# A change to a kernel

A Trainium2 kernel in raw Bass. Each change is traced through the code before it is run; then its result is given, and at the end why.

## The inputs

From the reference program:

~~~python
D_MODEL = 1024
BATCH = 1
SEQ = 128
DEPTH = 2
DEC_BATCH = 1
DEC_SEQ = 128
PAST_LEN = 128
GRID_W = 64
GLA_HEADS = 4
GLA_DK = 64
GLA_DV = 128
GLA_KEY = GLA_HEADS * GLA_DK
GLA_VAL = GLA_HEADS * GLA_DV
GLA_GATE_RANK = 16
GLA_GATE_NORM = 16.0
GLA_CHUNK = 64
CONV_CH = 256
CONV_WIDTH = 31
NA_HEADS = 4
NA_HD = 64
NA_DIM = NA_HEADS * NA_HD
NA_WIN_ROWS = 8
NA_WIN_COLS = 16
NA_QBLOCK = 16
NA_KBLOCK = NA_QBLOCK + NA_WIN_COLS
MIX_WIDTH = GLA_VAL + CONV_CH + NA_DIM
IN_SPLITS = (GLA_KEY, GLA_KEY, GLA_VAL, GLA_VAL, 2 * GLA_GATE_RANK, 2 * CONV_CH, NA_DIM, NA_DIM, NA_DIM)
IN_WIDTH = 2 * GLA_KEY + 2 * GLA_VAL + 2 * GLA_GATE_RANK + 2 * CONV_CH + 3 * NA_DIM
N_EXPERTS = 64
TOP_K = 8
N_GROUPS = 8
TOPK_GROUPS = 4
EXPERT_DIM = 256
SHARED_DIM = 256
ROUTED_SCALE = 2.5
MOE_BLOCK = 128
EPS = 1e-6
kernel_name = 'hybrid_gla_conv_natten_moe_diffusion_step'
~~~

The reference program's inputs, by name, type and shape:

~~~text
x_prompt: float32 [1, 128, 1024]
x_sample: float32 [1, 128, 1024]
state_gla: float32 [1, 2, 2, 4, 64, 128]
cache_na_k: float32 [1, 2, 4, 128, 64]
cache_na_v: float32 [1, 2, 4, 128, 64]
c: float32 [1, 1024]
c_ctx: float32 [1024]
w_ada: float32 [2, 1024, 6144]
b_ada: float32 [2, 6144]
norm_mix: float32 [2, 1024]
norm_ffn: float32 [2, 1024]
w_in: float32 [2, 1024, 2848]
gla_w_gate: float32 [2, 2, 16, 256]
gla_b_gate: float32 [2, 2, 256]
gla_out_norm: float32 [2, 128]
conv_dw: float32 [2, 31, 256]
conv_dw_b: float32 [2, 256]
conv_ln_g: float32 [2, 256]
conv_ln_b: float32 [2, 256]
conv_pw: float32 [2, 256, 256]
na_q_norm: float32 [2, 64]
na_k_norm: float32 [2, 64]
na_rpb: float32 [2, 4, 15, 31]
w_out: float32 [2, 1024, 1024]
router_w: float32 [2, 1024, 64]
router_bias: float32 [2, 64]
exp_w_gate: float32 [2, 64, 1024, 256]
exp_w_up: float32 [2, 64, 1024, 256]
exp_w_down: float32 [2, 64, 256, 1024]
sh_w_gate: float32 [2, 1024, 256]
sh_w_up: float32 [2, 1024, 256]
sh_w_down: float32 [2, 256, 1024]
~~~

## The kernel

This version passes the check below. Parts that the changes do not touch are left out, as marked.

~~~python
import concourse.bass as bass
from concourse import mybir
F32 = mybir.dt.float32
BF16 = mybir.dt.bfloat16
ALU = mybir.AluOpType
ACT = mybir.ActivationFunctionType
AX = mybir.AxisListType
P = 128
D = 1024
KT = D // P
DEPTH = 2
STREAMS = 2
HEADS = 4
DK = 64
DV = 128
PAIRS = HEADS // 2
RANK = 16
CONV_CH = 256
TAPS = 31
HALO = TAPS // 2
GRID_W = 64
WIN_ROWS = 8
WIN_COLS = 16
RPB_COLS = 2 * WIN_COLS - 1
RPB_HEAD = (2 * WIN_ROWS - 1) * RPB_COLS
IN_WIDTH = 2848
EXPERTS = 64
GROUPS = 8
PER_GROUP = EXPERTS // GROUPS
TOP_K = 8
TOP_GROUPS = 4
FF = 256
ROUTED_SCALE = 2.5
EPS = 1e-6
LEVELS = 7
NEVER = -1e30
SLOTS = 4
SLOT = 3 * KT * FF
ADA_CHUNKS = 12
ADA_FIRST = 4
IN_CHUNKS = [(1536, 544), (0, 512), (512, 512), (2080, 768), (1024, 512)]
OUT_CHUNKS = 2
PRE_SLOTS = 3
C_ADA = len(IN_CHUNKS)
C_OUT = C_ADA + ADA_CHUNKS
C_SH = C_OUT + OUT_CHUNKS
PRE = C_SH + 1
ADA_LATER = ADA_CHUNKS - ADA_FIRST
ADA_EARLY = 5
ADA_GLA = 9
UNITS_IN = [(0, 0, 2 * RANK, True, None)] + [(0, 2 * RANK + P * j, P, True, None) for j in range(4)]
# ... lines 52 to 55 left out
LAST_UNIT = [max(u for u, unit in enumerate(UNITS_IN) if unit[0] == c) for c in range(len(IN_CHUNKS))]
PROJ_BANKS = (2, 3, 6, 7)
STORES = 4
TILE = 32
WIDTHS = [(4,), (1, 1, 1, 1), (2, 2), (3, 1), (2, 2), (1, 1, 1, 1), (3, 1), (2, 2), (2, 2), (1, 1, 1, 1),
          (3, 1), (2, 2), (2, 2), (1, 1, 1, 1), (3, 1), (2, 2), (2, 2), (3, 1), (1, 1, 1, 1), (2, 2), (3, 1),
          (2, 1, 1), (2, 2), (3, 1), (2, 2), (1, 1, 1, 1)]
PASSES = len(WIDTHS)
WIDE = [sum(ws.count(w) for ws in WIDTHS) for w in range(5)]
def placed():
    at = {w: sum(WIDE[w + 1:]) for w in range(1, 5)}
    experts = []
    for ws in WIDTHS:
        first = 0
        experts.append([])
        for w in ws:
            experts[-1].append((at[w], first, w))
            at[w] += 1
            first += w
    return experts
PLACED = placed()
LOADED = [(p, r) for p, experts in enumerate(PLACED) for r, first, w in experts]
EXPERT_PASS = [p for p, r in LOADED]
assert sorted(r for p, r in LOADED) == list(range(EXPERTS)) and all(sum(ws) == P // TILE for ws in WIDTHS)
LEFT_ROUNDS = 2
R_DW, R_DWB, R_LNG, R_LNB, R_ON, R_QN, R_KN, R_END = 0, 31, 32, 33, 34, 35, 36, 37
SIGNALS = """x_loaded c_loaded const_set const_step matrices c_sig c_step first_in0 first_in1
# ... lines 83 to 93 left out
def rpb_window(rpb, layer, head, half):
    flat = rpb.rearrange("l h r c -> l (h r c)")
    first = head * RPB_HEAD + (WIN_ROWS - 2 + half) * RPB_COLS + (WIN_COLS - 1) - (GRID_W - 1)
    row = flat[layer, first:first + 1]
    ap = [list(d) for d in row.ap]
    return bass.AP(row.tensor, row.offset, [[1, GRID_W], [RPB_COLS, 2], [1, GRID_W]])
def expert_slot(e):
    return (e + 2) % SLOTS
def build(nc, A):
    def sb(name, shape, dt=F32):
        return nc.alloc_sbuf_tensor(name, shape, dt)
    s = {name: nc.alloc_semaphore(name) for name in SIGNALS}
    ring = sb("ring", [P, SLOTS, SLOT])
# ... lines 107 to 150 left out
        def __init__(self, base):
            self.base, self.at = base, 0
        def take(self, n):
            self.at += n
            return self.base[:, self.at - n:self.at]
# ... lines 156 to 174 left out
    E = h[:, :, :].rearrange("p s (l n) -> p s l n", n=P)
    X = hT[:, :, :].rearrange("p k n -> p (k n)").rearrange("p (b l n) -> p b l n", b=2, n=P)
# ... lines 177 to 188 left out
    Y = hTf[:, 0:D]
    tmf = tm[:].rearrange("p l n -> p (l n)")
    G = [tmf[:, 128 * b:128 * (b + 1)].bitcast(BF16).rearrange("p (s n) -> p s n", s=STREAMS)
         for b in range(2)]
    S = tmf[:, 384:640].rearrange("p (s n) -> p s n", s=STREAMS)
# ... lines 194 to 211 left out
    order_i = naf[0:EXPERTS, 1348:1412].bitcast(mybir.dt.int32)
# ... lines 213 to 216 left out
    ps = nc.alloc_psum_tensor("ps", [P, 8, 512], F32)
    def bank(b, lo=0, hi=512):
        return ps[:, b, lo:hi]
    const_steps = [0]
    def step(ins):
        const_steps[0] += 1
        ins.then_inc(s["const_step"], 1)
    def steps_done(eng):
        eng.wait_ge(s["const_step"], const_steps[0])
    def keep(view, cond, fill, base, pattern, mult):
        step(nc.gpsimd.affine_select(out=view, in_=view, compare_op=cond, fill=fill, base=base,
                                     pattern=pattern, channel_multiplier=mult))
    def number(view, pattern, base=0, mult=0):
        step(nc.gpsimd.iota(view, pattern, base=base, channel_multiplier=mult,
                            allow_small_or_imprecise_dtypes=True))
    def halves(lv):
        w = P >> (lv + 1)
        return ([t[:, lv, :].rearrange("p (b a r) -> p b a r", a=2, r=w)[:, :, a, :]
                 for t in (mf, mb, maskf, maskb)] for a in range(2))
    def ada_product(w, out):
        for kt in range(KT):
            for c in range(4):
                last = nc.tensor.matmul(out[32 * c:32 * (c + 1), :], cs[:, kt, :], w[:, kt, P * c:P * (c + 1)],
                                        start=(kt == 0), stop=(kt == KT - 1))
        return last
    def ada_weights(slot):
        return ring[:, slot, 0:KT * 512].rearrange("p (k n) -> p k n", k=KT)
    def ada_columns(which, n):
        return A["w_ada"][which, :, 512 * n:512 * (n + 1)].rearrange("(p k) n -> p k n", k=KT)
    def load_bias(eng, which, lo, hi, sem):
        for c in range(4):
            eng.dma_start(ada[32 * c + 2:32 * c + 3, lo:hi, :],
                          A["b_ada"][bass.ds(which, 1), :].rearrange("l (n c m) -> l n c m", c=4, m=P)[:, lo:hi, c, :])\
               .then_inc(sem, 16)
    CONSTANTS = ((cs, 0.0), (ident, 0.0), (flip, 0.0), (pick, 0.0), (mf, 1.0), (mb, 1.0), (suf, 1.0), (maskf, 1.0),
# ... lines 252 to 255 left out
    with nc.Block() as block:
        @block.gpsimd
        def _(pool):
            number(wanted[:], [[1, LEFT_ROUNDS * P]])
            number(expert_no[:], [[0, EXPERTS]], mult=1)
            pool.wait_ge(s["const_set"], len(CONSTANTS))
            keep(ident[:], ALU.not_equal, 1.0, 0, [[-1, P]], 1)
            keep(flip[:], ALU.not_equal, 1.0, -(P - 1), [[1, P]], 1)
            for c in range(4):
                for st in range(STREAMS):
                    keep(pick[:, c, st, :], ALU.not_equal, 1.0, -(32 * c + st), [[0, P]], 1)
            keep(mf[:, LEVELS, :], ALU.is_ge, 0.0, 0, [[1, P]], -1)
            keep(mb[:, LEVELS, :], ALU.is_ge, 0.0, 0, [[-1, P]], 1)
            keep(suf[:, 0, :], ALU.is_ge, 0.0, -1, [[-1, P]], 1)
            keep(suf[:, 1, :], ALU.is_ge, 0.0, -1, [[1, P]], -1)
            step(nc.gpsimd.memset(maskf[:, LEVELS, :], 0.0))
            rows = [maskr[64 * half:64 * half + 64, :].rearrange("p (r k) -> p r k", k=GRID_W) for half in range(2)]
            for half in range(2):
                steps_done(pool)
                keep(rows[half][:, :, 0:48], ALU.is_ge, NEVER, -(GRID_W - 1 - 8), [[0, 2], [1, 48]], 1)
            steps_done(pool)
            keep(tri8[:], ALU.is_ge, 0.0, -1, [[1, GROUPS], [-1, GROUPS]], 0)
            steps_done(pool)
            for c in range(4):
                for st in range(STREAMS):
                    keep(pick[:, c, st, :], ALU.not_equal, 1.0, -(32 * c + 2), [[0, P]], 1)
            keep(maskf[:, LEVELS, :], ALU.not_equal, 2.0, 0, [[-1, P]], 1)
            for half in range(2):
                steps_done(pool)
                keep(rows[half][:, :, 16:64], ALU.is_ge, NEVER, GRID_W - 1 + 7 - 16, [[0, 2], [-1, 48]], -1)
            steps_done(pool)
        @block.sync
        def _(sp):
            sp.dma_start(craw[:, 0, 0, :], A["c_ctx"].rearrange("(p k) -> p k", k=KT)).then_inc(s["c_loaded"], 16)
            sp.dma_start(craw[:, 0, 1, :], A["c"][0].rearrange("(p k) -> p k", k=KT)).then_inc(s["c_loaded"], 16)
            for n in range(ADA_FIRST):
                sp.dma_start(ada_weights(n), ada_columns(0, n)).then_inc(first_in[n], 16)
            for st, name in ((0, "x_prompt"), (1, "x_sample")):
                sp.dma_start(x[:, st, :], A[name][0]).then_inc(s["x_loaded"], 16)
            sp.wait_ge(s["x_loaded"], 32)
        @block.tensor
        def _(pe):
            pe.wait_ge(s["c_step"], 1)
            for n in range(ADA_FIRST):
                pe.wait_ge(first_in[n], 16)
                ada_product(ada_weights(n), ps[:, n, 0:P]).then_inc(s["first_done"], 1)
        @block.scalar
        def _(act):
            act.wait_ge(s["c_loaded"], 32)
            nc.scalar.activation(craw[:, 1], craw[:, 0], ACT.Sigmoid).then_inc(s["c_sig"], 1)
            for n in range(ADA_FIRST):
                act.wait_ge(s["first_done"], n + 1)
                nc.scalar.copy(ada[:, n, :], ps[:, n, 0:P]).then_inc(s["first_kept"], 1)
            act.wait_ge(s["first_kept"], ADA_FIRST)
            load_bias(act, 0, 0, ADA_FIRST, s["first_bias"])
            act.wait_ge(s["first_bias"], 64)
        @block.vector
        def _(dve):
            for t, val in CONSTANTS:
                nc.vector.memset(t[:], val).then_inc(s["const_set"], 1)
            dve.wait_ge(s["c_sig"], 1)
            dve.wait_ge(s["const_set"], 1)
            nc.vector.tensor_tensor(cs[:, :, 0:2].rearrange("p k s -> p s k"), craw[:, 0], craw[:, 1],
                                    ALU.mult).then_inc(s["c_step"], 1)
    def dma_in(eng, out, in_, sem):
        eng.dma_start(out, in_).then_inc(sem, 16)
    def pre_slot(n):
        return n % PRE_SLOTS
    def pre_loaded(eng, n):
        eng.wait_ge(chunk_in[pre_slot(n)], 16 * (n // PRE_SLOTS + 1))
    def load_gate_up(eng, slot, weights, sem):
        for j, w in enumerate(weights):
            dma_in(eng, slot[:, KT * FF * j:KT * FF * (j + 1)].rearrange("p (k n) -> p k n", k=KT),
                   w.rearrange("(p k) n -> p k n", k=KT), sem)
    def load_down(eng, slot, w, sem):
        dma_in(eng, slot[:, 2 * KT * FF:SLOT].rearrange("p (j n) -> p j n", j=2),
               w.rearrange("(p j) n -> p j n", j=2), sem)
    def gate_up(slot, k):
        return slot[:, 0:2 * KT * FF].rearrange("p (a k n) -> p a k n", a=2, k=KT)[:, :, k, :]
    def down(slot, j, half):
        return slot[:, 2 * KT * FF:SLOT].rearrange("p (j n) -> p j n", j=2)[:, j, 512 * half:512 * (half + 1)]
    def chunk_used(eng, n):
        if n < C_ADA:
            eng.wait_ge(s["proj_done"], LAST_UNIT[n] + 1)
        elif n < C_OUT:
            eng.wait_ge(s["ada_done"], n - C_ADA + 1)
        elif n < C_SH:
            eng.wait_ge(s["mix_shown"], 2 * (n - C_OUT + 1))
        else:
            eng.wait_ge(s["sh_done"], STREAMS)
    chunk_in = [s["chunk_in0"], s["chunk_in1"], s["chunk_in2"]]
    gate_in = [s["gate_in0"], s["gate_in1"], s["gate_in2"], s["gate_in3"]]
    down_in = [s["down_in0"], s["down_in1"], s["down_in2"], s["down_in3"]]
    N_SMALL, N_VEC, N_ATTN = 18, 8, 2 * HEADS + 2
    layers = nc.Fori(0, DEPTH)
    layer = layers.__enter__()
    following = (layer + 1) % DEPTH
    with nc.Block() as block:
        @block.sync
        def _(sp):
            dma_in(sp, gbc[:], A["norm_mix"][bass.ds(layer, 1), :].partition_broadcast(P)[:, 0, :], s["norm_in"])
            for n in range(PRE):
                if n >= PRE_SLOTS:
                    chunk_used(sp, n - PRE_SLOTS)
                slot = ring[:, pre_slot(n), :]
                sem = chunk_in[pre_slot(n)]
                if C_ADA <= n < C_OUT:
                    m = n - C_ADA
                    dma_in(sp, ada_weights(pre_slot(n)), ada_columns(layer, ADA_FIRST + m) if m < ADA_LATER else
                           ada_columns(following, m - ADA_LATER), sem)
                elif n < C_ADA:
                    c0, cw = IN_CHUNKS[n]
                    dma_in(sp, slot[:, 0:KT * cw].rearrange("p (k n) -> p k n", k=KT),
                           A["w_in"][layer, :, c0:c0 + cw].rearrange("(p k) n -> p k n", k=KT), sem)
                elif n < C_SH:
                    c0 = 512 * (n - C_OUT)
                    dma_in(sp, slot[:, 0:KT * 512].rearrange("p (k n) -> p k n", k=KT),
                           A["w_out"][layer, :, c0:c0 + 512].rearrange("(k p) n -> p k n", p=P), sem)
                else:
                    load_gate_up(sp, slot, [A[w][layer] for w in ("sh_w_gate", "sh_w_up")], s["shared_in"])
                    load_down(sp, slot, A["sh_w_down"][layer], s["shared_in"])
                if n == 1:
                    for r0, r1, name in ((R_DW, R_DWB, "conv_dw"),):
                        dma_in(sp, vec[r0:r1, :], A[name][layer], s["small_in"])
                    for r, name in ((R_DWB, "conv_dw_b"), (R_LNG, "conv_ln_g"), (R_LNB, "conv_ln_b")):
                        dma_in(sp, vec[r:r + 1, :], A[name][bass.ds(layer, 1), :], s["small_in"])
                    dma_in(sp, vec[R_ON:R_ON + 1, 0:DV], A["gla_out_norm"][bass.ds(layer, 1), :], s["small_in"])
                    dma_in(sp, vec[R_ON:R_ON + 1, DV:2 * DV], A["gla_out_norm"][bass.ds(layer, 1), :], s["small_in"])
                    for r, name in ((R_QN, "na_q_norm"), (R_KN, "na_k_norm")):
                        for j in range(CONV_CH // DK):
                            dma_in(sp, vec[r:r + 1, DK * j:DK * (j + 1)], A[name][bass.ds(layer, 1), :], s["vec_in"])
                    dma_in(sp, gk[:], A["na_k_norm"][bass.ds(layer, 1), :].partition_broadcast(P)[:, 0, :], s["small_in"])
                    for dr in range(2):
                        dma_in(sp, wg[RANK * dr:RANK * (dr + 1), 256 * dr:256 * (dr + 1)],
                               A["gla_w_gate"][layer, dr], s["small_in"])
                        dma_in(sp, wg[32:33, 256 * dr:256 * (dr + 1)],
                               A["gla_b_gate"][layer, dr:dr + 1, :], s["small_in"])
                        for e in range(2):
                            dma_in(sp, s0[DK * e:DK * (e + 1), dr, e::2, :],
                                   A["state_gla"][0, layer, dr, e::2].rearrange("h d v -> d h v"), s["small_in"])
                    dma_in(sp, wpw[:], A["conv_pw"][layer].rearrange("(c p) n -> p c n", p=P), s["small_in"])
                    dma_in(sp, wr[:], A["router_w"][layer].rearrange("(p k) n -> p k n", k=KT), s["small_in"])
                    dma_in(sp, rbias[:], A["router_bias"][bass.ds(layer, 1), :].partition_broadcast(P)[:, 0, :], s["small_in"])
                if n == C_ADA - 1:
                    sp.wait_ge(s["h_ready"], STREAMS)
                    dma_in(sp, gbc[:], A["norm_ffn"][bass.ds(layer, 1), :].partition_broadcast(P)[:, 0, :], s["norm_in"])
                if n == PRE_SLOTS:
                    for half in range(2):
                        for hh in range(HEADS):
                            sp.dma_start(
                                biasr[64 * half:64 * (half + 1), hh, :].rearrange("p (r k) -> p r k", k=GRID_W),
                                rpb_window(A["na_rpb"], layer, hh, half)).then_inc(s["attn_in"], 16)
                    for a, name in enumerate(("cache_na_k", "cache_na_v")):
                        dma_in(sp, kvc[:, a, :].rearrange("p (h d) -> p h d", h=HEADS),
                               A[name][0, layer].rearrange("h t d -> t h d"), s["attn_in"])
            sp.wait_ge(s["order_ready"], 1)
            def gate_up_free(k):
                slot = expert_slot(k)
                if k >= SLOTS:
                    sp.wait_ge(s["gu_done"], EXPERT_PASS[k - SLOTS] + 1)
                elif slot < PRE_SLOTS:
                    chunk_used(sp, max(n for n in range(PRE) if pre_slot(n) == slot))
                else:
                    sp.wait_ge(s["st_kept"], 1)
                    sp.wait_ge(s["go_ready"], STREAMS)
                    sp.wait_ge(s["stored"], 16 * STORES * (layer + 1))
            for p in range(PASSES):
                wave = [k for k in range(EXPERTS) if EXPERT_PASS[k] == p]
                e = {}
                for k in wave:
                    r = LOADED[k][1]
                    e[k] = sp.value_load(order_i[0:1, r:r + 1], min_val=0, max_val=EXPERTS - 1)
                    gate_up_free(k)
                    load_gate_up(sp, ring[:, expert_slot(k), :],
                                 [A[w][layer, bass.ds(e[k], 1)][0] for w in ("exp_w_gate", "exp_w_up")],
                                 gate_in[expert_slot(k)])
                for k in wave:
                    if k >= SLOTS:
                        sp.wait_ge(s["Y_shown"], 2 * EXPERT_PASS[k - SLOTS] + 2)
                    load_down(sp, ring[:, expert_slot(k), :], A["exp_w_down"][layer, bass.ds(e[k], 1)][0],
                              down_in[expert_slot(k)])
        def rsqrt_dve(dve, link, k, ss, v, r0, t, r, scale):
            nc.vector.tensor_scalar(v, ss, scale, EPS, ALU.mult, ALU.add).then_inc(s["var_ready"], 1)
            dve.wait_ge(s["root_ready"], k + 1)
            link(nc.vector.tensor_tensor(t, r0, r0, ALU.mult))
            link(nc.vector.tensor_tensor(t, t, v, ALU.mult))
            link(nc.vector.tensor_scalar(t, t, -0.5, 1.5, ALU.mult, ALU.add))
            link(nc.vector.tensor_tensor(r, r0, t, ALU.mult))
        def rsqrt_act(act, link, k, v, r0):
            act.wait_ge(s["var_ready"], k + 1)
            link(nc.scalar.activation(r0, v, ACT.Ln))
            nc.scalar.activation(r0, r0, ACT.Exp, scale=-0.5).then_inc(s["root_ready"], 1)
        def numbers(k, part):
            at, n = ((0, 2), (20, 16), (10, 2), (100, 4), (120, 4), (140, 2))[k]
            return sm[:, at + n * part:at + n * (part + 1)]
        N_IN, N_QK, N_CONV, N_GLA, N_FFN = 0, 1, 2, 3, 5
        conv_mean = sm[:, 150:152]
        mx = sm[:, 152:160]
        p_sum = sm[:, 160:168]
        p_inv = sm[:, 168:176]
        def decayed(eng, tt, g):
            st, a, dr = g // 4, g // 2 % 2, g % 2
            eng.wait_ge(s["E_ready"], g + 1)
            if g >= 2:
                eng.wait_ge(s["pair_shown"], 2 * (g - 1))
            q_, k_ = (t[:, a, P * st:P * (st + 1)] for t in (qT, kT))
            for lv in range(LEVELS):
# ... lines 463 to 470 left out
        def ada_bank(m):
            return bank(m % 2 if m < ADA_EARLY else 4 + m % 2 if m < ADA_GLA else 5, 0, P)
        @block.tensor
        def _(pe):
            mm = nc.tensor.matmul
            def show(n, st, b):
                for c in range(4):
                    last = mm(bank(b, P * c, P * (c + 1)), pick[:, c, st, :], ada[:, n, :], start=True, stop=True)
                return last
            def modulation(k):
                for st in range(STREAMS):
                    for half in range(2):
                        show(6 * k + 2 + half, st, 4 * st + half)
                    for half in range(2):
                        last = show(6 * k + half, st, 4 * st + 2 + half)
                    last.then_inc(s["mod_shown"], 1)
            def turn_h(k):
                for st in range(STREAMS):
                    pe.wait_ge(s["h_ready"], STREAMS * k + st + 1)
                    ht = h[:, st, :].rearrange("t (p k) -> t k p", k=KT)
                    for kt in range(KT):
                        last = nc.tensor.transpose(bank(4 * st + kt // 4, P * (kt % 4), P * (kt % 4 + 1)),
                                                   ht[:, kt, :], ident[:])
                    last.then_inc(s["hT_shown"], 1)
            def ada_step(m):
                pre_loaded(pe, C_ADA + m)
                if m == 0:
                    pe.wait_ge(s["la_ready"], STREAMS)
                elif m == ADA_EARLY + 1:
                    pe.wait_ge(s["cat_conv"], 1)
                elif m > ADA_GLA:
                    pe.wait_ge(s["ada_kept"], m)
                elif m != ADA_EARLY and m > 1:
                    pe.wait_ge(s["ada_kept"], m - 1)
                ada_product(ada_weights(pre_slot(C_ADA + m)), ada_bank(m)).then_inc(s["ada_done"], 1)
            modulation(0)
            turn_h(0)
            pe.wait_ge(s["hT_ready"], STREAMS)
            for u, (c, c0, w, by_channel, st) in enumerate(UNITS_IN):
# ... lines 510 to 513 left out
                cw = IN_CHUNKS[c][1]
                wt = ring[:, pre_slot(c), 0:KT * cw].rearrange("p (k n) -> p k n", k=KT)[:, :, c0:c0 + w]
                b = PROJ_BANKS[u % len(PROJ_BANKS)]
                for kt in range(KT):
# ... lines 518 to 609 left out
            def decays(g):
                st, a, dr = g // 4, g // 2 % 2, g % 2
                if g:
                    pe.wait_ge(s["E_ready"], g)
                m = (mf, mb)[dr]
                for b in range(2):
                    last = mm(bank(b), la[:, st, dr, P * a:P * (a + 1)],
                              m[:, 4 * b:4 * (b + 1), :].rearrange("p l n -> p (l n)"), start=True, stop=True)
                last.then_inc(s["decay_shown"], 1)
# ... lines 619 to 672 left out
            def mix(half, st, tiles):
                w = ada_weights(pre_slot(C_OUT + half))
                for kt in tiles:
                    last = mm(bank(PROJ_BANKS[2 * half + st]), cat[:, kt, P * st:P * (st + 1)], w[:, kt, :],
                              start=(kt == HEADS), stop=(kt == HEADS - 1))
                return last
            for half in range(2):
                pre_loaded(pe, C_OUT + half)
                if half == 1:
                    pe.wait_ge(s["st_kept"], 1)
                for st in range(STREAMS):
                    mix(half, st, range(HEADS, KT))
            for st in range(STREAMS):
                pe.wait_ge(s["go_ready"], st + 1)
                for hh in range(HEADS):
                    last = nc.tensor.transpose(bank(st, P * hh, P * (hh + 1)), gg[:, st, P * hh:P * (hh + 1)], ident[:])
# ... lines 689 to 744 left out
            def gather(X_bank, onehot, half):
                for k in range(KT // 2):
                    for st in range(STREAMS):
                        for part in range(3):
                            last = mm(bank(X_bank, P * k, P * (k + 1)), hs[:, part, st, KT // 2 * half + k, :],
                                      onehot[:, st],
                                      start=(st == 0 and part == 0), stop=(st == STREAMS - 1 and part == 2))
                return last
            def tiles(p):
                k0 = EXPERT_PASS.index(p)
                return [(TILE * (first + i), expert_slot(k0 + c))
                        for c, (r, first, w) in enumerate(PLACED[p]) for i in range(w)]
            def gate_up_pass(b, tiles):
                for kt in range(KT):
                    for first, slot in tiles:
                        last = mm(ps[first:first + TILE, 4, :], X_e[:, b, kt, first:first + TILE],
                                  gate_up(ring[:, slot, :], kt), start=(kt == 0), stop=(kt == KT - 1))
                return last
            def turn_weights():
                for st in range(STREAMS):
                    nc.tensor.transpose(bank(5, FF + P * st, FF + P * (st + 1)),
                                        S[:, st], ident[:])
            def turn_acts():
                a_in = acts[:, 0, :].rearrange("t (p j) -> t j p", j=2)
                for j in range(2):
                    last = nc.tensor.transpose(bank(5, P * j, P * (j + 1)), a_in[:, j, :], ident[:])
                return last
            def down_pass(tiles, half):
                for j in range(2):
                    for first, slot in tiles:
                        last = mm(ps[first:first + TILE, 7, :], turn[:, P * j + first:P * j + first + TILE],
                                  down(ring[:, slot, :], j, half), start=(j == 0), stop=(j == 1))
                return last
            def scatter():
                for st in range(STREAMS):
                    for half in range(2):
                        last = mm(bank(2 * st + half), turn[:, FF + P * st:FF + P * (st + 1)],
                                  Y[:, 512 * half:512 * (half + 1)], start=False, stop=False, skip_group_check=True)
                return last
# ... lines 784 to 798 left out
                        last = mm(bank(2 * st + half), sh_actT[:, st, P * j:P * (j + 1)], down(shared, j, half),
                                  start=False, stop=False, skip_group_check=True)
                last.then_inc(s["sh_done"], 1)
            for p in range(PASSES):
                q = p % 2
                used = [EXPERT_PASS.index(p) + c for c in range(len(PLACED[p]))]
                for k in used:
                    pe.wait_ge(gate_in[expert_slot(k)], 32 * (k // SLOTS + 1))
                pe.wait_ge(s["X_kept"], 2 * p + 2)
                gate_up_pass(q, tiles(p)).then_inc(s["gu_done"], 1)
                if p:
                    pe.wait_ge(s["Y_kept"], 2 * p)
                    scatter().then_inc(s["scattered"], 1)
                pe.wait_ge(s["S_ready"], p + 1)
                turn_weights()
                pe.wait_ge(s["act_done"], p + 1)
                turn_acts().then_inc(s["turned"], 1)
                if p + 1 < PASSES:
                    pe.wait_ge(s["G_ready"], p + 2)
                    gather(6, G[1 - q], 0).then_inc(s["X_shown"], 1)
                for k in used:
                    pe.wait_ge(down_in[expert_slot(k)], 16 * (k // SLOTS + 1))
                pe.wait_ge(s["turn_kept"], p + 1)
                down_pass(tiles(p), 0).then_inc(s["Y_shown"], 1)
                if p + 1 < PASSES:
                    pe.wait_ge(s["X_kept"], 2 * p + 3)
                    gather(6, G[1 - q], 1).then_inc(s["X_shown"], 1)
                pe.wait_ge(s["Y_kept"], 2 * p + 1)
                down_pass(tiles(p), 1).then_inc(s["Y_shown"], 1)
            pe.wait_ge(s["Y_kept"], 2 * PASSES)
            scatter().then_inc(s["scattered"], 1)
            left_any = pe.value_load(any_left_i[0:1, 0:1], min_val=0, max_val=STREAMS * P)
            with pe.If(left_any > 0):
                pe.wait_ge(s["scattered"], PASSES)
                pe.sem_inc(s["left_done"], 1)
                left_tiles = [(TILE * i, 0) for i in range(P // TILE)]
                with pe.Fori(0, EXPERTS) as k:
                    tokens = pe.value_load(left_i[0:1, bass.ds(k, 1)], min_val=0, max_val=STREAMS * P)
                    for r in range(LEFT_ROUNDS):
                        m = k * LEFT_ROUNDS + r + 1
                        with pe.If(tokens > P * r):
                            pe.wait_ge(s["left_G"], m)
                            gather(6, G[0], 0).then_inc(s["left_Xs"], 1)
# ... lines 842 to 862 left out
        def _(act):
            count = [0]
            def link(ins):
                count[0] += 1
                ins.then_inc(s["act_step"], 1)
                act.wait_ge(s["act_step"], count[0])
            def two(b):
                return ps[:, b:b + 2, :].rearrange("p b n -> p (b n)")
            def squares(k):
                for st in range(STREAMS):
                    if k == N_FFN:
                        act.wait_ge(s["x_mid"], 3 + st)
                    last = nc.scalar.activation(h[:, st, :], x[:, st, :], ACT.Square,
                                                accum_out=numbers(k, 0)[:, st:st + 1])
                last.then_inc(s["square_done"], 1)
            def keep_hT(k):
                for st in range(STREAMS):
                    act.wait_ge(s["hT_shown"], STREAMS * k + st + 1)
                    nc.scalar.copy(hT[:, :, P * st:P * (st + 1)], two(4 * st).rearrange("p (k n) -> p k n", n=P))\
                      .then_inc(s["hT_ready"], 1)
            squares(0)
            rsqrt_act(act, link, N_IN, numbers(N_IN, 1), numbers(N_IN, 2))
            def keep_ada(m):
                act.wait_ge(s["ada_done"], m + 1)
                nc.scalar.copy(ada[:, (ADA_FIRST + m) % ADA_CHUNKS, :], ada_bank(m)).then_inc(s["ada_kept"], 1)
            keep_hT(0)
            for u, (c, c0, w, by_channel, st) in enumerate(UNITS_IN):
# ... lines 890 to 892 left out
                if u == 0:
                    last = nc.scalar.copy(lrT[0:2 * RANK, :], ps[0:2 * RANK, b, 0:STREAMS * P])
                elif c == 0:
                    last = nc.scalar.copy(ci[:, u - 1, :], wide)
                elif c == 1 and u < 7:
                    last = nc.scalar.mul(qT[:, u - 5, :], wide, float(DK) ** -0.5)
                elif c == 1:
                    last = nc.scalar.copy(kT[:, u - 7, :], wide)
                else:
# ... lines 902 to 976 left out
            act.wait_ge(s["X_ready"], 8)
            nc.scalar.copy(hflat[0:DK, 0:1024], ps[0:DK, 6:8, :].rearrange("p b n -> p (b n)")).then_inc(s["st_kept"], 1)
            for st in range(STREAMS):
                rsqrt_act(act, link, N_GLA + st, numbers(N_GLA + st, 1), numbers(N_GLA + st, 2))
# ... lines 981 to 984 left out
            act.wait_ge(s["bias_next"], 64)
            act.wait_ge(s["stored"], layer * (16 * STORES) + 16 * STORES)
            squares(N_FFN)
            rsqrt_act(act, link, N_FFN, numbers(N_FFN, 1), numbers(N_FFN, 2))
# ... lines 989 to 1011 left out
            def keep_X(b, half):
                return nc.scalar.copy(X_e[:, b, KT // 2 * half:KT // 2 * (half + 1), :],
                                      bank(6).rearrange("p (k n) -> p k n", n=P))
# ... lines 1015 to 1023 left out
            for p in range(PASSES):
                act.wait_ge(s["gu_done"], p + 1)
                act.wait_ge(s["sh_act"], STREAMS)
                nc.scalar.activation(silu[:, 0, :], bank(4, 0, FF), ACT.Silu).then_inc(s["silu_done"], 1)
# ... lines 1028 to 1062 left out
        def _(dve):
            count = [0]
            def link(ins):
                count[0] += 1
                ins.then_inc(s["dve_step"], 1)
                dve.wait_ge(s["dve_step"], count[0])
            tt, ts, stt = nc.vector.tensor_tensor, nc.vector.tensor_scalar, nc.vector.scalar_tensor_tensor
            def two(b):
                return ps[:, b:b + 2, :].rearrange("p b n -> p (b n)")
            tmflat = tm[:].rearrange("p l n -> p (l n)")
            def modulate(k, norm):
                dve.wait_ge(s["square_done"], k + 1)
                rsqrt_dve(dve, link, norm, *[numbers(norm, j) for j in range(5)], 1.0 / D)
                dve.wait_ge(s["norm_in"], 16 * (k + 1))
                for st in range(STREAMS):
                    dve.wait_ge(s["mod_shown"], STREAMS * k + st + 1)
                    link(stt(out=tmflat, in0=two(4 * st), scalar=1.0, in1=gbc[:], op0=ALU.add, op1=ALU.mult))
                    link(stt(out=h[:, st, :], in0=x[:, st, :], scalar=numbers(norm, 4)[:, st:st + 1], in1=tmflat,
                             op0=ALU.mult, op1=ALU.mult))
                    tt(h[:, st, :], h[:, st, :], two(4 * st + 2), ALU.add).then_inc(s["h_ready"], 1)
# ... lines 1083 to 1175 left out
            for st in range(STREAMS):
# ... lines 1177 to 1185 left out
                g4 = gg[:, st, :].rearrange("p (h n) -> p h n", n=DV)
                tt(g4, g4, t4, ALU.mult).then_inc(s["go_ready"], 1)
            dve.wait_ge(s["go_ready"], STREAMS)
            for half in range(2):
                for st in range(STREAMS):
# ... lines 1191 to 1249 left out
            dve.wait_ge(s["sorted_shown"], 1)
            nc.vector.tensor_copy(order_i, ps[0:EXPERTS, 7, 256:256 + EXPERTS]).then_inc(s["order_ready"], 1)
            link(nc.vector.tensor_copy(load, ps[0:EXPERTS, 7, 320:320 + EXPERTS]))
            link(tt(load, load, caps[0:EXPERTS, :], ALU.subtract))
# ... lines 1254 to 1260 left out
            def runs(p):
                out = []
                for r, first, w in PLACED[p]:
                    if out and out[-1][0] + out[-1][3] == r and out[-1][2] == w:
                        out[-1][3] += 1
                    else:
                        out.append([r, first, w, 1])
                return [(r, TILE * first, TILE * w, n) for r, first, w, n in out]
            def spread(t, r, cap, n):
                return t[:, :, r:r + n].unsqueeze(3).broadcast_to([P, STREAMS, n, cap])
            def onehot(out, p):
                for r, first, cap, n in runs(p):
                    last = tt(out[:, :, first:first + n * cap].rearrange("p s (n c) -> p s n c", n=n),
                              wanted[:, 0:cap].unsqueeze(1).unsqueeze(1).broadcast_to([P, STREAMS, n, cap]),
                              spread(place, r, cap, n), ALU.is_equal)
                return last
            def weigh(hot, p):
                for r, first, cap, n in runs(p):
                    last = tt(S[:, :, first:first + n * cap].rearrange("p s (n c) -> p s n c", n=n),
                              hot[:, :, first:first + n * cap].rearrange("p s (n c) -> p s n c", n=n),
                              spread(gate, r, cap, n), ALU.mult)
                return last
# ... lines 1283 to 1291 left out
            for p in range(PASSES):
                dve.wait_ge(s["silu_done"], p + 1)
                tt(acts[:, 0, :], silu[:, 0, :], bank(4, FF, 2 * FF), ALU.mult).then_inc(s["act_done"], 1)
                dve.wait_ge(s["Y_shown"], 2 * p + 1)
                nc.vector.tensor_copy(Y[:, 0:512], bank(7)).then_inc(s["Y_kept"], 1)
                if p + 1 < PASSES:
                    dve.wait_ge(s["G_ready"], p + 2)
                    weigh(G[(p + 1) % 2], p + 1).then_inc(s["S_ready"], 1)
                if p + 2 < PASSES:
                    dve.wait_ge(s["S_ready"], p + 1)
                    onehot(G[p % 2], p + 2).then_inc(s["G_ready"], 1)
                dve.wait_ge(s["Y_shown"], 2 * p + 2)
                nc.vector.tensor_copy(Y[:, 512:1024], bank(7)).then_inc(s["Y_kept"], 1)
            left_any = dve.value_load(any_left_i[0:1, 0:1], min_val=0, max_val=STREAMS * P)
            with dve.If(left_any > 0):
# ... lines 1307 to 1309 left out
                with dve.Fori(0, EXPERTS) as k:
                    tokens = dve.value_load(left_i[0:1, bass.ds(k, 1)], min_val=0, max_val=STREAMS * P)
                    for r in range(LEFT_ROUNDS):
                        m = k * LEFT_ROUNDS + r + 1
                        with dve.If(tokens > P * r):
# ... lines 1315 to 1318 left out
                            dve.wait_ge(s["left_hot"], m)
                            tt(S, G[0], gate[:, :, bass.ds(k, 1)].broadcast_to([P, STREAMS, P]), ALU.mult)\
                              .then_inc(s["left_G"], 1)
                            dve.wait_ge(s["left_silu"], m)
# ... lines 1323 to 1337 left out
        @block.gpsimd
        def _(pool):
            with pool.If(layer < 1):
                for lv in range(LEVELS):
                    w = P >> (lv + 1)
# ... lines 1343 to 1352 left out
                    step(nc.gpsimd.memset(late[3], 0.0))
                steps_done(pool)
                for lv in range(LEVELS):
                    w = P >> (lv + 1)
# ... lines 1357 to 1365 left out
                    keep(early[3], ALU.is_ge, 0.0, 2 * w - 1, blocks_up, -1)
                steps_done(pool)
                pool.sem_inc(s["matrices"], 1)
            with pool.Else():
                pool.sem_inc(s["matrices"], 1)
            pool.wait_ge(s["attn_in"], 16 * N_ATTN)
            nc.gpsimd.tensor_tensor(biasr, biasr, maskr[:].unsqueeze(1).broadcast_to([P, HEADS, P]), ALU.add)\
              .then_inc(s["bias_ready"], 1)
            pool.wait_ge(s["small_in"], 16 * N_SMALL)
            pool.wait_ge(s["nq_ready"], 1)
            nc.gpsimd.tensor_tensor(kco.rearrange("p (h d) -> p h d", h=HEADS),
                                    nq[:, 0, 256:512].rearrange("p (h d) -> p h d", h=HEADS),
                                    gk[:].unsqueeze(1).broadcast_to([P, HEADS, DK]), ALU.mult).then_inc(s["kco_ready"], 1)
            pool.wait_ge(s["kco_ready"], 1)
            dma_in(pool, A["new_cache_na_k"][0, layer].rearrange("h t d -> t h d"),
                   kco.rearrange("p (h d) -> p h d", h=HEADS), s["stored"])
            dma_in(pool, A["new_cache_na_v"][0, layer].rearrange("h t d -> t h d"),
                   nax[:, 0, 512:768].rearrange("p (h d) -> p h d", h=HEADS), s["stored"])
            pool.wait_ge(s["pv_shown"], 1)
            pool.wait_ge(s["X_ready"], 1)
            for g in range(1, 8):
                decayed(pool, nc.gpsimd.tensor_tensor, g)
            pool.wait_ge(s["st_kept"], 1)
            for dr in range(2):
                dma_in(pool, A["new_state_gla"][0, layer, dr].rearrange("h d v -> d h v"),
                       hflat[0:DK, 512 * dr:512 * (dr + 1)].rearrange("p (h v) -> p h v", h=HEADS), s["stored"])
            pool.wait_ge(s["stored"], layer * (16 * STORES) + 16 * STORES)
            pool.wait_ge(s["hT_shown"], 2 * STREAMS)
            for part, kept, left in ((0, "hs1", "rest1"), (1, "hs2", "rest2")):
                for st in range(STREAMS):
                    pool.wait_ge(s[kept], st + 1)
                    nc.gpsimd.tensor_tensor(h[:, st, :].rearrange("t (n k) -> t k n", k=KT),
                                            h[:, st, :].rearrange("t (n k) -> t k n", k=KT), hs[:, part, st],
                                            ALU.subtract).then_inc(s[left], 1)
    with nc.Block() as block:
        @block.gpsimd
        def _(pool):
            for name in SIGNALS:
                if name not in ("stored", "const_step", "x_loaded", "c_sig", "c_step", "y_out", "c_loaded", "const_set",
                                "first_in0", "first_in1", "first_in2", "first_in3", "first_done", "first_kept",
                                "first_bias"):
                    pool.sem_clear(s[name])
    layers.__exit__(None, None, None)
    with nc.Block() as block:
        @block.sync
        def _(sp):
            sp.dma_start(A["y_prompt"][0], x[:, 0, :]).then_inc(s["y_out"], 16)
            sp.dma_start(A["y_sample"][0], x[:, 1, :]).then_inc(s["y_out"], 16)
            sp.wait_ge(s["y_out"], 32)
_INS = ["x_prompt", "x_sample", "state_gla", "cache_na_k", "cache_na_v", "c", "c_ctx", "w_ada", "b_ada", "norm_mix",
        "norm_ffn", "w_in", "gla_w_gate", "gla_b_gate", "gla_out_norm", "conv_dw", "conv_dw_b", "conv_ln_g",
        "conv_ln_b", "conv_pw", "na_q_norm", "na_k_norm", "na_rpb", "w_out", "router_w", "router_bias", "exp_w_gate",
        "exp_w_up", "exp_w_down", "sh_w_gate", "sh_w_up", "sh_w_down"]
_OUTS = [("y_prompt", (1, 128, 1024)), ("y_sample", (1, 128, 1024)), ("new_state_gla", (1, 2, 2, 4, 64, 128)),
         ("new_cache_na_k", (1, 2, 4, 128, 64)), ("new_cache_na_v", (1, 2, 4, 128, 64))]
def kernel(**inputs):
    import numpy as _np
    import concourse.bacc as _bacc
    from concourse.bass_utils import run_bass_kernel_spmd as _run
    nc = _bacc.Bacc("TRN2", target_bir_lowering=False, num_devices=1)
    arrays, tensors = {}, {}
    for name in _INS:
        a = _np.ascontiguousarray(inputs[name])
        arrays[f"in_{name}"] = a
        tensors[name] = nc.dram_tensor(f"in_{name}", a.shape, F32, kind="ExternalInput").ap()
    for name, shape in _OUTS:
        tensors[name] = nc.dram_tensor(f"out_{name}", shape, F32, kind="ExternalOutput").ap()
# ... lines 1433 to 1436 left out
~~~

## The check

Each version is built for the chip and then run in the instruction-level simulator with its race detector on. The run must end, and the outputs must be finite and agree with the reference within bounds. A version can fail by a data race, a semaphore race, a deadlock, NaN or inf, wrong values, a read of memory that it has not written, or a refusal by the build. The simulator fills memory that was never written with NaN and refuses most reads of bytes that still belong to an earlier tile. The race detector takes semaphore waits and drains, with what follows from them, as order. Queue order serves between TensorE's matmuls and transposes, except in the row-tile case below; on another engine it does not order a compute instruction's write after an earlier compute instruction's read, whatever the distance. It also counts as data races, when nothing orders them, two engines on one PSUM bank and 32-partition quadrant, reads included; two matmuls from different row tiles of one tiling mode into one bank and quadrant; and two Pool instructions in which different Q7 cores both read or both write the same 16 partitions, the cores being counted from each operand's start partition. A wait on an engine's compute instruction covers its earlier compute instructions. Most reads of SBUF or PSUM bytes last written under another tensor's name are refused, padding included.

## Change 1, to the kernel above

~~~diff
--- before.py
+++ after.py
@@ -343,6 +343,13 @@
             eng.wait_ge(s["mix_shown"], 2 * (n - C_OUT + 1))
         else:
             eng.wait_ge(s["sh_done"], STREAMS)
+    def slot_first_free(eng, slot):
+        if slot < PRE_SLOTS:
+            chunk_used(eng, max(n for n in range(PRE) if pre_slot(n) == slot))
+        else:
+            eng.wait_ge(s["st_kept"], 1)
+            eng.wait_ge(s["go_ready"], STREAMS)
+            eng.wait_ge(s["stored"], 16 * STORES * (layer + 1))
     chunk_in = [s["chunk_in0"], s["chunk_in1"], s["chunk_in2"]]
     gate_in = [s["gate_in0"], s["gate_in1"], s["gate_in2"], s["gate_in3"]]
     down_in = [s["down_in0"], s["down_in1"], s["down_in2"], s["down_in3"]]
@@ -409,31 +416,18 @@
                         dma_in(sp, kvc[:, a, :].rearrange("p (h d) -> p h d", h=HEADS),
                                A[name][0, layer].rearrange("h t d -> t h d"), s["attn_in"])
             sp.wait_ge(s["order_ready"], 1)
-            def gate_up_free(k):
-                slot = expert_slot(k)
-                if k >= SLOTS:
-                    sp.wait_ge(s["gu_done"], EXPERT_PASS[k - SLOTS] + 1)
-                elif slot < PRE_SLOTS:
-                    chunk_used(sp, max(n for n in range(PRE) if pre_slot(n) == slot))
-                else:
-                    sp.wait_ge(s["st_kept"], 1)
-                    sp.wait_ge(s["go_ready"], STREAMS)
-                    sp.wait_ge(s["stored"], 16 * STORES * (layer + 1))
             for p in range(PASSES):
                 wave = [k for k in range(EXPERTS) if EXPERT_PASS[k] == p]
-                e = {}
                 for k in wave:
                     r = LOADED[k][1]
-                    e[k] = sp.value_load(order_i[0:1, r:r + 1], min_val=0, max_val=EXPERTS - 1)
-                    gate_up_free(k)
+                    e = sp.value_load(order_i[0:1, r:r + 1], min_val=0, max_val=EXPERTS - 1)
+                    if k >= SLOTS:
+                        sp.wait_ge(s["gu_done"], EXPERT_PASS[k - SLOTS] + 1)
+                    else:
+                        slot_first_free(sp, expert_slot(k))
                     load_gate_up(sp, ring[:, expert_slot(k), :],
-                                 [A[w][layer, bass.ds(e[k], 1)][0] for w in ("exp_w_gate", "exp_w_up")],
+                                 [A[w][layer, bass.ds(e, 1)][0] for w in ("exp_w_gate", "exp_w_up")],
                                  gate_in[expert_slot(k)])
-                for k in wave:
-                    if k >= SLOTS:
-                        sp.wait_ge(s["Y_shown"], 2 * EXPERT_PASS[k - SLOTS] + 2)
-                    load_down(sp, ring[:, expert_slot(k), :], A["exp_w_down"][layer, bass.ds(e[k], 1)][0],
-                              down_in[expert_slot(k)])
         def rsqrt_dve(dve, link, k, ss, v, r0, t, r, scale):
             nc.vector.tensor_scalar(v, ss, scale, EPS, ALU.mult, ALU.add).then_inc(s["var_ready"], 1)
             dve.wait_ge(s["root_ready"], k + 1)
@@ -817,7 +811,7 @@
                     pe.wait_ge(s["G_ready"], p + 2)
                     gather(6, G[1 - q], 0).then_inc(s["X_shown"], 1)
                 for k in used:
-                    pe.wait_ge(down_in[expert_slot(k)], 16 * (k // SLOTS + 1))
+                    pe.wait_ge(down_in[expert_slot(k)], layer * (16 * EXPERTS // SLOTS) + 16 * (k // SLOTS + 1))
                 pe.wait_ge(s["turn_kept"], p + 1)
                 down_pass(tiles(p), 0).then_inc(s["Y_shown"], 1)
                 if p + 1 < PASSES:
@@ -1397,13 +1391,23 @@
                     nc.gpsimd.tensor_tensor(h[:, st, :].rearrange("t (n k) -> t k n", k=KT),
                                             h[:, st, :].rearrange("t (n k) -> t k n", k=KT), hs[:, part, st],
                                             ALU.subtract).then_inc(s[left], 1)
+            pool.wait_ge(s["order_ready"], 1)
+            for k in range(EXPERTS):
+                r = LOADED[k][1]
+                e = pool.value_load(order_i[0:1, r:r + 1], min_val=0, max_val=EXPERTS - 1)
+                if k >= SLOTS:
+                    pool.wait_ge(s["Y_shown"], 2 * EXPERT_PASS[k - SLOTS] + 2)
+                else:
+                    slot_first_free(pool, expert_slot(k))
+                load_down(pool, ring[:, expert_slot(k), :], A["exp_w_down"][layer, bass.ds(e, 1)][0],
+                          down_in[expert_slot(k)])
     with nc.Block() as block:
         @block.gpsimd
         def _(pool):
             for name in SIGNALS:
                 if name not in ("stored", "const_step", "x_loaded", "c_sig", "c_step", "y_out", "c_loaded", "const_set",
                                 "first_in0", "first_in1", "first_in2", "first_in3", "first_done", "first_kept",
-                                "first_bias"):
+                                "first_bias", "down_in0", "down_in1", "down_in2", "down_in3"):
                     pool.sem_clear(s[name])
     layers.__exit__(None, None, None)
     with nc.Block() as block:
~~~

### Trace

1. The diff, hunk by hunk.
 - Adds `slot_first_free(eng, slot)`, which waits on the `chunk_used` semaphores, or on `st_kept`, `go_ready` and `stored`.
 - SP loop: drops `gate_up_free`, the dict `e` and the second `for k in wave` loop with its `Y_shown` wait and `load_down`. Gate/up loads stay.
 - PE: the `down_in` wait gains `layer * (16 * EXPERTS // SLOTS)`.
 - Pool: after the last subtraction it waits `order_ready`, then for 64 experts reads `order_i`, waits, and issues `load_down` into ring columns 4096 to 6143 of a slot.
 - Clear list: `down_in0..3` are no longer cleared.

2. Name scope. `slot_first_free` is defined above `layer = layers.__enter__()`, yet it reads `layer`. It is a closure over a local of `build`, called only inside the later block, when `layer` is bound. `pre_slot` and `chunk_used` are defined before it as well. No name is missing.

3. SP gate/up loads. The waits are the same: `gu_done >= EXPERT_PASS[k-4]+1` for k >= 4, else the first-free waits. Pass 0 holds k=0 (one width of 4), pass 1 holds k=1..4, pass 2 k=5,6. The slots are (k+2)%4: k=0→2, 1→3, 2→0, 3→1, 4→2. The removed waits on SP are the `Y_shown` ones. Did any gate/up load need them? For k=4, slot 2 gate/up columns 0:4096 were read by pass 0's `gate_up_pass`, which `gu_done >= 1` covers. Columns 4096:6144 are not touched by `load_gate_up`. For k=5, slot 3, the wait is `gu_done >= 2`, after k=1 was used in pass 1. No need for `Y_shown` there.

4. Could two gate/up loads now share `gate_in` in flight, since SP runs further ahead? k and k+4 share it. k+4 is issued only after `gu_done` of k's pass, and PE reached that after `gate_in[...] >= 32*(k//4+1)`. Both DMAs of k had landed. The count stays unambiguous.

5. Pool down loads, write after read. For k=4, Pool waits `Y_shown >= 2*0+2 = 2`, which PE increments after both `down_pass` halves of pass 0. For k=5 it is `Y_shown >= 4`, after pass 1's two halves. For k=63, k-4=59: the last pass has four experts, k=60..63, so 59 lies in pass 24 and the wait is 50. Each previous reader of the down columns is PE in the pass named. Ordered.

6. Down loads, first round. k=0, slot 2: the largest n with n%3==2 below PRE=5+12+2+1=20 is 17=C_OUT, so `mix_shown >= 2`. k=2, slot 0: n=18, `mix_shown >= 4`. k=3, slot 1: n=19=C_SH, `sh_done >= 2`; the printed increment follows the shared down matmuls. The earlier SP preload into each slot was awaited by PE before the increment for the chunks, and the old code used the same waits for these bytes. k=1, slot 3: `st_kept >= 1`, `go_ready >= 2`, `stored >= 64*(layer+1)`.

7. Moving engine can lose waits that SP had collected by order. SP had passed `chunk_used` for n=0..16, `h_ready >= 2` and `order_ready`. Does Pool lack something? Pool waits `order_ready >= 1`, set by DVE after `sorted_shown` from PE, late in the router. PE by then had finished every chunk through the mix products, since its queue is in order and its matmuls complete in order. Slot 3 may carry aliased buffers in lines left out. Pool itself works on such buffers (`decayed`, left out partly). A Pool DMA after a Pool compute is not ordered by the queue, but `st_kept` comes after `X_ready >= 8`. That count needs Pool's decayed operands.

8. Pool's last compute before the DMAs is the subtraction on `h`, reading `hs`. The ring is a separate allocation in the printed lines, so the DMA does not touch `h`. `order_i` lies in `naf`.

9. `order_i` reads on Pool. Written by DVE with `.then_inc(s["order_ready"], 1)` and awaited by Pool. Could something overwrite `order_i` before Pool's read for k=63? Pool reads it before issuing load 63, and PE's pass 25 cannot do its down product without that load. The leftover branch on PE starts after `scattered >= PASSES`, past that point. DVE's copy of `Y` for pass 25 is past it also. An overwriter between `gu_done` 26 and that point would sit in unseen lines; the printed DVE pass loop has none.

10. Deadlock question. Pool goes k by k; PE pass p needs all down loads of pass p. k=4 needs pass 0's `Y_shown` 2, which needs only down k=0, already issued. Pool sits at k=1 until `st_kept` and at k=3 until `sh_done`; both come from PE before its pass loop and do not need Pool's later items. In general k-4 is in an earlier pass because no pass has more than four experts. `order_ready` needs the router, and the router may need `rest1`/`rest2`, which Pool gives before it waits. Pool has no later work in this block. No cycle.

11. Counts of `down_in`. Slot 2 takes k=0,4,…,60: 16 loads of 16, that is 256. `16*64//4 = 256`. Layer 0: k=0 waits 16, k=60 waits 256. Layer 1: the semaphore starts at 256, k=0 waits 272, k=60 waits 512. Since `down_in*` left the clear list, the counts agree. 512 is no new size: `gate_in` reaches 32*16=512 within a layer.

12. Could k+4's increments help a wait for k? The Trainium skill's DMA page warns of two DMAs in flight on one semaphore. Load k+4 is issued after `Y_shown` of k's pass, which follows PE's `down_in` wait for k. Across layers, layer 0's last load was awaited by PE before the block ended. One load in flight per semaphore.

13. Legality. A DMA from Pool uses the software generator. fp32 to fp32, no transpose; dimension 0 is 128 partitions; each partition takes 2x1024 contiguous floats. The dynamic `layer` in a Pool DMA exists already in the `new_cache_na_k` store; `value_load` on non-SP engines exists on PE and DVE. The register `e` lives for one trip. PE's wait with `layer *` mirrors ACT's wait on `stored`; `nc.Fori` gives the loop to the whole core. Descriptor count per load is small and at most four loads are open.

14. Leftover branch: its weight loads and their semaphores are in lines left out. If they used `down_in` the dropped clear would matter, but the printed lines do not show this.

15. Forecast. The riskiest access is the Pool load into slot 3's down columns at k=1, closed by `eng.wait_ge(s["st_kept"], 1)` with `go_ready` and `stored`; the steady loads are closed by `Y_shown >= 2*EXPERT_PASS[k-4]+2`, and the uncleared counts by the 256 per layer. No fault was found, so the version is expected to pass.

Verdict before the run: it passes the check (chance of passing: 86 in 100).

### Result

The version passed the check. It also gave the right result on a Trainium2 chip.

## Why change 1 passed

A near version failed with a semaphore race:

~~~text
SemaphoreRace: Pool (I-9150) drains, which waits for semaphore $129 down_in2 to reach 512, the software DGE's count for the DMAs it queued on it, but the semaphore is at 256 after being decremented or cleared without a dma_reset: on hardware Pool is still waiting (dma_reset the semaphore before clearing it).
~~~

From that version to this one:

~~~diff
--- before.py
+++ after.py
@@ -812,5 +812,5 @@
                     gather(6, G[1 - q], 0).then_inc(s["X_shown"], 1)
                 for k in used:
-                    pe.wait_ge(down_in[expert_slot(k)], 16 * (k // SLOTS + 1))
+                    pe.wait_ge(down_in[expert_slot(k)], layer * (16 * EXPERTS // SLOTS) + 16 * (k // SLOTS + 1))
                 pe.wait_ge(s["turn_kept"], p + 1)
                 down_pass(tiles(p), 0).then_inc(s["Y_shown"], 1)
@@ -1408,5 +1408,5 @@
                 if name not in ("stored", "const_step", "x_loaded", "c_sig", "c_step", "y_out", "c_loaded", "const_set",
                                 "first_in0", "first_in1", "first_in2", "first_in3", "first_done", "first_kept",
-                                "first_bias"):
+                                "first_bias", "down_in0", "down_in1", "down_in2", "down_in3"):
                     pool.sem_clear(s[name])
     layers.__exit__(None, None, None)
~~~

The most fragile place is the semaphore `down_in`. The change moves its DMAs from `sp` to `pool`, so the software DGE now queues them, while the block at the loop's end runs `pool.sem_clear(s[name])` on every name not exempted.

The near version cleared `down_in2`. Its slot takes k = 0, 4, …, 60, which is 16 loads of 16, or 256 a layer. After two layers the DGE's count is 512, but the semaphore, cleared after layer 0, holds 256. The message says exactly this: Pool drains for 512 with 256 present, "without a dma_reset", and on hardware would still be waiting.

The passing version adds "down_in0" to "down_in3" to the exempt names, as `stored`, also raised by Pool DMAs, already was. PE's wait gains `layer * (16 * EXPERTS // SLOTS)`, so layer 1 waits for 272 to 512; without the offset, layer 1's waits would be met by layer 0's 256 (not run).

In the kernel before the change SP issued these loads, so the clear met no software DGE count. The rule comes from the message.

Reuse of the bytes is kept by `pool.wait_ge(s["Y_shown"], 2 * EXPERT_PASS[k - SLOTS] + 2)`, and the first round by `slot_first_free`.

The trace in hindsight. The forecast was right. Step 11 decided it: 256 a layer, offset and exemption agree. It checked only PE's waits, though, and missed that the software DGE keeps its own running count, which forbids the clear whatever PE waits for. Step 10 is false in "both come from PE before its pass loop": `st_kept` is raised by `nc.scalar.copy` on ScalarE; only `sh_done` comes from PE, and the conclusion stands. Steps 7 and 14 rested on left-out lines (aliases in slot 3, router order, leftover loads), and step 10 on "the router may need". The pass settles for this run that none of these broke it.

To carry over. When DMAs move from SP to Pool, check whether their semaphore is cleared between loop trips without a dma_reset; if it is left uncleared instead, check that every wait on it carries the per-trip total.
